# A change to a kernel

A Trainium2 kernel in Tile. Each change is traced through the code before it is run; then its result is given, and at the end why.

## The inputs

From the reference program:

~~~python
D_MODEL = 1024
BATCH = 1
SEQ = 256
DEPTH = 2
CHUNK = 64
EPS = 1e-6
POOL_WINDOWS = (2, 4, 8, 16)
POOL_GROUP = D_MODEL // 4
POOL_WIDTH = 4 * POOL_GROUP
SGU_LEN = 128
SGU_HEAD_DIM = 128
SGU_WIDTH = D_MODEL
SGU_HEADS = SGU_WIDTH // SGU_HEAD_DIM
GLA_HEADS = 4
GLA_KW = D_MODEL // 2
GLA_VW = D_MODEL
GLA_DK = GLA_KW // GLA_HEADS
GLA_DV = GLA_VW // GLA_HEADS
GLA_RANK = 16
GLA_TAU = 16.0
SB_HEAD_DIM = 128
SB_WIDTH = D_MODEL
SB_HEADS = SB_WIDTH // SB_HEAD_DIM
SB_QBLOCK = 128
EVEN_SIZES = (POOL_WIDTH, SGU_WIDTH, SGU_WIDTH, POOL_WIDTH + SGU_WIDTH)
ODD_SIZES = (GLA_KW, GLA_KW, GLA_VW, GLA_RANK, SB_WIDTH, SB_WIDTH, SB_WIDTH, GLA_VW + SB_WIDTH)
EVEN_IN = sum(EVEN_SIZES)
ODD_IN = sum(ODD_SIZES)
EVEN_MIX = POOL_WIDTH + SGU_WIDTH
ODD_MIX = GLA_VW + SB_WIDTH
N_EVEN = (DEPTH + 1) // 2
N_ODD = DEPTH // 2
DEPTH_2 = 1
MIX_WIDTH = D_MODEL
D_CONV = MIX_WIDTH // 2
D_SSM = MIX_WIDTH - D_CONV
CONV_HEAD_DIM = 64
CONV_HEADS = D_CONV // CONV_HEAD_DIM
def setup_inputs(seed=0):
    out = dict(first_inputs(seed))
    for name, value in second_inputs(seed + 1).items():
        if name != "x":
            out[name + "_2"] = value
    return out
def setup_inputs(seed=0):
    import zlib
    import numpy as np
    out = dict(_drawn_inputs(seed))
    spreads = {}
    factors = {'pool_scale': 4.191,
     'sgu_norm_g': 8.0,
     'sgu_b': 3.499,
     'gla_gate_b': 8.0,
     'gla_norm_g': 8.0,
     'ffn1_norm_2': 7.069,
     'lambda_re_2': 64.0,
     'lambda_im_2': 22.832,
     'log_dt_2': 26.8,
     'ssm_b_re_2': 32.608,
     'ssm_b_im_2': 33.008,
     'ssm_c_re_2': 34.808,
     'ssm_c_im_2': 32.248,
     'glu_b_2': 28.426,
     'out_norm_conv_2': 27.477,
     'out_norm_ssm_2': 24.925,
     'ffn2_norm_2': 8.0}
    for name, (base, spread) in spreads.items():
        noise = np.random.default_rng([zlib.crc32(name.encode()), seed]).standard_normal(out[name].shape)
        drawn = base * np.exp(spread * noise) if base else spread * noise
        out[name] = __import__('jax').numpy.asarray(drawn.astype(out[name].dtype))
    for name, factor in factors.items():
        out[name] = (out[name] * factor).astype(out[name].dtype)
    return out
~~~

## The kernel

This version passes the check below. Parts that the changes do not touch are left out, as marked.

~~~python
import math
from collections import deque
from contextlib import ExitStack
from itertools import chain
import numpy as np
import concourse.bass as bass
import concourse.tile as tile
from concourse import mybir
from concourse._compat import with_exitstack
F32 = mybir.dt.float32
F32R = mybir.dt.float32r
U32 = mybir.dt.uint32
# ... lines 13 to 16 left out
D = 1024
# ... lines 18 to 129 left out
def build(ctx, tc, I, out, dbg=None):
# ... lines 131 to 133 left out
    rawp = pool("rawp", 4)
# ... lines 135 to 146 left out
    V, A, P, PE = nc.vector, nc.scalar, nc.gpsimd, nc.tensor
# ... lines 148 to 165 left out
    c1, c2 = sil[:, 0:8], sil[:, 8:16]
# ... lines 167 to 171 left out
    class Clock:
        def __init__(self):
            self.n, self.due = 0, deque()
        def after(self, n, fn):
            self.due.append((self.n + n, fn))
        def run(self):
            later = deque()
            while self.due:
                at, fn = self.due.popleft()
                if at <= self.n:
                    fn()
                else:
                    later.append((at, fn))
            self.due = later
        def flush(self):
            while self.due:
                self.n += 1
                self.run()
    clock = Clock()
    after = clock.after
# ... lines 192 to 196 left out
    def silu(dst, src):
        A.activation(dst, src, AF.Silu)
        table[0] = None
    def split(dst_hi, dst_lo, src):
        A.activation(dst_hi, src, AF.Copy)
        V.tensor_tensor(dst_lo, src, dst_hi.bitcast(F32), ALU.subtract)
    class Stream:
        RAW, LIVE = 4, 4
        def __init__(self):
            self.items, self.raws, self.ready = [], deque(), deque()
            self.loaded = self.at = self.live = self.held = 0
            self.still = False
        def add(self, kind, src, use=None):
            self.items.append((kind, src, use))
        def load(self):
            while self.loaded < len(self.items) and len(self.raws) + self.held < self.RAW and not self.still:
                kind, src, _ = self.items[self.loaded]
# ... lines 214 to 216 left out
                raw = rawp.tile([128, 2048], F32, tag="raw", name="raw")
                if callable(src):
                    src(raw)
                else:
                    nc.sync.dma_start(raw, src)
                self.raws.append(raw)
                self.loaded += 1
        def one(self, defer=None):
            self.load()
            kind, src, use = self.items[self.at]
            self.at += 1
            if kind == "g":
                both = tuple(hp.tile([128, 2048], F32, tag=g, name=g) for g in ("hi", "lo"))
                for h in range(2):
                    src(both[h], h)
                self.ready.append(both)
# ... lines 233 to 235 left out
            if kind == "w":
                hi = hp.tile([128, 2048], F32R, tag="hi", name="hi")
                lo = hp.tile([128, 2048], F32R, tag="lo", name="lo")
                A.activation(hi, raw, AF.Copy)
                rest = lambda: V.tensor_tensor(lo, raw, hi.bitcast(F32), ALU.subtract)
                if defer is None:
                    rest()
                else:
                    defer.append(rest)
                    self.held += 1
                self.ready.append((hi, lo))
                self.live += 1
            elif kind == "f":
                self.ready.append(raw)
# ... lines 250 to 253 left out
        def tick(self, n, mods=True, defer=None):
            while n and self.at < len(self.items):
                self.load()
                kind = self.items[self.at][0]
                if not self.raws and kind != "g":
                    return
                if kind in "wg" and self.live >= self.LIVE or kind == "f" and self.held >= self.RAW or (
                        kind == "m" and not mods):
                    return
                n -= kind != "f"
                self.one(defer)
# ... lines 265 to 268 left out
        def done(self, n):
            self.live -= n
        def free(self, n):
            self.held -= n
            self.load()
    S = Stream()
    def block(release=0, units=1, mods=True):
        S.done(release)
        clock.run()
        if mods:
            next(side[0], None)
        S.tick(units, mods)
# ... lines 281 to 283 left out
    pending = deque()
# ... lines 285 to 287 left out
    def mod(kind, b, cv, bias, name, g=None, half=False, early=False):
        st = {}
        def use(u):
            def run(raw):
                if u == 0:
                    if not early:
                        settle(1)
                    st["acc"] = big([128, D], "macc") if early else accp.tile([128, D], F32, tag="acc", name="macc")
                acc = st["acc"]
                for jj in range(2):
                    j = 2 * u + jj
                    src = raw[:, jj * D:(jj + 1) * D]
                    if j == 0:
                        A.activation(acc, src, AF.Copy, scale=cv[:, 0:1])
                    else:
                        V.scalar_tensor_tensor(acc, src, cv[:, j:j + 1], acc, ALU.mult, ALU.add)
                if u == 3:
                    pending.append(final)
                    if not early:
                        after(4, lambda: settle(0 if pending and pending[0] is final else 1))
            return run
        def final():
            acc = st["acc"]
            if kind == "gate":
                G = bcp.tile([128, D], F32, tag="gate", name=f"G_{name}")
                for h in range(2):
# ... lines 314 to 319 left out
                    A.activation(G[:, c], ps, AF.Copy, scale=0.5 if half else 1.0)
# ... lines 321 to 353 left out
    for it in mod("S", 0, c1, "ada0_sc", "e", g="g0", early=True) + mod("H", 1, c1, "ada0_sh", "e", early=True):
# ... lines 355 to 367 left out
    weave(chunk_units(I["we"], range(6)) + [("f", I["poolw"][0], None)] + gate_order(I["we"], 6, I["weo"], EG),
          mod("S", 3, c1, "ada1_sc", "o", g="g1") + mod("H", 4, c1, "ada1_sh", "o")
          + mod("gate", 2, c1, "ada0_g", "e"), lead=4, trail=4)
    weave(chunk_units(I["wo"], range(10)) + gate_order(I["wo"], 10, I["woo"], OG),
          mod("S", 6, c2, "m_sc1", "f1", g="n_f1") + mod("H", 7, c2, "m_sh1", "f1")
          + mod("gate", 5, c1, "ada1_g", "o") + mod("gate", 8, c2, "m_g1", "f1", half=True)
# ... lines 374 to 396 left out
    def sumsq(src, ss):
        junk = tp.tile([128, D], F32, tag="xn", name="junk", bufs=1)
        A.activation(junk[:, 0:src.shape[-1]], src, AF.Square, accum_out=ss)
# ... lines 400 to 407 left out
        ps = [(alloc or aux)([128, 4, 128], "pT") for _ in range(2)]
# ... lines 409 to 420 left out
        PE.matmul(ps, lhsT=ah, rhs=bh, start=start, stop=False)
        PE.matmul(ps, lhsT=ah, rhs=bl, start=False, stop=False)
        PE.matmul(ps, lhsT=al, rhs=bh, start=False, stop=stop)
    def tok(us, t, wait=False, mid=None, mods=True, at=4):
        ps = mmt([128, 512], "ptok")
        ks = [(k, us[k // 4], slice((k % 4) * 512, (k % 4) * 512 + 512)) for k in range(8)]
        if wait:
            for k, (hi, _), c in ks:
                PE.matmul(ps, lhsT=xh[:, k, tslice(t)], rhs=hi[:, c], start=k == 0, stop=False)
                PE.matmul(ps, lhsT=xl[:, k, tslice(t)], rhs=hi[:, c], start=False, stop=False)
            for k, (_, lo), c in ks:
                PE.matmul(ps, lhsT=xh[:, k, tslice(t)], rhs=lo[:, c], start=False, stop=k == 7)
        else:
            for k, (hi, lo), c in ks:
                if k == at and mid is not None:
                    mid()
                if k == 4 and mid is None:
                    S.done(t)
                    S.tick(1, mods)
                mm3(ps, xh[:, k, tslice(t)], xl[:, k, tslice(t)], hi[:, c], lo[:, c], k == 0, k == 7)
        return ps
    class Chan:
        def __init__(self, us, q, wait=False):
            self.ps = mmt([128, 2, T], "pchan")
            self.todo = deque()
            for j in range(2):
                three = [[], [], []]
                for k in range(8):
                    hi, lo = us[k // 4]
                    o = (k % 4) * 512 + (2 * q + j) * 128
                    c = slice(o, o + 128)
                    for n, (a, b) in enumerate(((hi[:, c], xh), (hi[:, c], xl), (lo[:, c], xh))):
                        three[n].append((j, a, b[:, k, :]))
# ... lines 454 to 458 left out
        def run(self, n=16):
            for _ in range(min(3 * n, len(self.todo))):
                j, a, b, start, stop = self.todo.popleft()
                PE.matmul(self.ps[:, j, :], lhsT=a, rhs=b, start=start, stop=stop)
            return self.ps
    def chan(us, q):
        r = Chan(us, q)
        r.run(8)
        S.tick(1)
        return r.run(8)
    def first_two(post, mid=None):
        us = [S.take(2), None]
        post(0, 0, tok(us[0], 0, True))
        block(0, 0, mid is None)
        us[1] = S.take(2)
        post(1, 0, tok(us[1], 0, mid=mid))
        block(0, 0, mid is None)
        for j in range(2):
            post(j, 1, tok(us[j], 1, mods=j == 1 or mid is None))
            block(1, 1, j == 1 or mid is None)
    def by_token(post):
        us = S.take(2)
        for t in range(2):
            post(t, tok(us, t))
# ... lines 483 to 488 left out
    class Out:
# ... lines 490 to 492 left out
        def unit(self, t, u, yh, yl, last=False):
            hi, lo = u
            for k in range(2):
                for h in range(2):
                    c = slice(k * D + h * 512, k * D + h * 512 + 512)
                    mm3(self.acc[t][h], yh[:, k, :], yl[:, k, :], hi[:, c], lo[:, c], not self.started[t] and k == 0,
# ... lines 499 to 514 left out
        ps = aux([128, n, 128], "pyT")
# ... lines 516 to 527 left out
    def tail(op, parts, gname, nxt):
# ... lines 529 to 531 left out
        los = []
        S.tick(2, False)
        for t in range(2):
            for j, (u, y) in enumerate(parts):
# ... lines 536 to 538 left out
                if t == 1:
                    S.done(1)
                    if j < n - 2:
                        S.tick(1, False)
                    elif j == n - 2:
                        nxt.b(0)
                        S.tick(1, False, los)
            ss = op.finish(t, G)
            for lo in los:
                lo()
            S.free(len(los))
            nxt.a(t, ss)
            block(0, t, False)
    def gated(order, mix, gname, nxt, begin=None):
        ys = {}
        def gate_chunk(c):
            us = S.take(2)
            y_ = ys[c] = []
            for t in range(2):
                ps = tok(us, t)
# ... lines 559 to 562 left out
                y_.append((h, l))
# ... lines 564 to 579 left out
        for c in order[2:]:
            for j, u in enumerate(S.take(2)):
                k = slice(2 * j, 2 * j + 2)
                parts.append((u, [(h[:, k, :], l[:, k, :]) for h, l in ys[c]]))
# ... lines 584 to 588 left out
    def even(nxt_in, nxt):
# ... lines 590 to 597 left out
        def post_v(j, t, ps):
            A.activation(v[t][:, j * 512:j * 512 + 512], ps, AF.Copy)
# ... lines 600 to 619 left out
        for j in range(2):
            def post_u(t, ps):
                A.activation(u[t][:, j * 512:j * 512 + 512], ps, AF.Copy)
# ... lines 623 to 628 left out
        def pool1(gp):
            pTt = big([128, 4, T], "pT")
            for gg in range(2):
                g = 2 * gp + gg
                ps = bank([128, 2, T], "ppool")
                for ct in range(2):
                    cs = slice(g * 256 + ct * 128, g * 256 + ct * 128 + 128)
                    PE.matmul(ps[:, ct, 0:128], lhsT=a[0][:, cs], rhs=pt[:, 0, g, :], start=True, stop=True)
                    PE.matmul(ps[:, ct, 128:256], lhsT=a[1][:, cs], rhs=pt[:, 1, g, :], start=True, stop=False)
                    PE.matmul(ps[:, ct, 128:144], lhsT=a[0][:, cs], rhs=pc[:, g, :], start=False, stop=True)
                A.activation(pTt[:, gg * 2:gg * 2 + 2, :], ps, AF.Copy)
            after(1, lambda: pool2(gp, pTt))
        def pool2(gp, pTt):
            pw = st["pw"].rearrange("p (g k d) -> p g k d", g=4, k=2)
            for t in range(2):
                ps = bank([128, 2, 256], "pya")
                for gg in range(2):
                    for ct in range(2):
                        PE.matmul(ps[:, gg, :], lhsT=pTt[:, gg * 2 + ct, tslice(t)], rhs=pw[:, 2 * gp + gg, ct, :],
                                  start=ct == 0, stop=ct == 1)
                c = slice(gp * 512, gp * 512 + 512)
                V.tensor_tensor(a[t][:, c], ps.rearrange("p g d -> p (g d)"), psc[:, c], ALU.mult)
            if gp == 1:
                S.free(1)
        for j in range(2):
            def post_a(t, ps):
                A.activation(a[t][:, j * 512:j * 512 + 512], ps, AF.Copy)
# ... lines 656 to 662 left out
    def odd(nxt_in, nxt):
# ... lines 664 to 667 left out
        def post_v(j, t, ps):
            A.activation(v[t][:, j * 512:j * 512 + 512], ps, AF.Copy)
        first_two(post_v, nxt_in)
        ps = aux([16, T], "pglr")
        for k in range(8):
            mm3(ps, wgh[:, k, :], wgl[:, k, :], xh[:, k, :], xl[:, k, :], k == 0, k == 7)
        A.activation(glr, ps, AF.Copy)
        sq = [[None, None], [None, None]]
        def post_cm(w, hf):
            def post(q, ps):
                if q == 0:
                    sq[hf][w] = big([128, 4, T], "sqk")
                A.activation(sq[hf][w][:, 2 * q:2 * q + 2, :], ps, AF.Copy)
# ... lines 681 to 693 left out
        def decay2():
# ... lines 695 to 698 left out
            V.scalar_tensor_tensor(B, B, 0.0, l, ALU.min, ALU.subtract)
# ... lines 700 to 702 left out
        def decay3():
# ... lines 704 to 708 left out
            V.tensor_tensor(l4, B4[:, :, 63:64].to_broadcast([128, 16, 64]), B4, ALU.subtract)
# ... lines 710 to 735 left out
        def gla_att():
            q, kb, l, att = st["q"], st["kb"], st["l"], st["att"]
            ke = st["ke"] = [yp.tile([128, 4, 128], F32, tag=n, name="ke") for n in ("yh", "yl")]
            for t in range(2):
# ... lines 740 to 742 left out
                A.activation(ke[t], ps, AF.Copy)
# ... lines 744 to 750 left out
        def gla_state(hp_):
            ke = st["ke"]
            Sx = st["S"] = [t2([128, 2, 256], "state") for _ in range(3)]
            for n in range(3):
# ... lines 755 to 760 left out
                if n == 0:
                    A.activation(Sx[0], ps, AF.Copy)
# ... lines 763 to 804 left out
        def sb_z(i):
# ... lines 806 to 817 left out
            V.tensor_tensor(lb, lb, l, ALU.subtract)
# ... lines 819 to 831 left out
        def sb_out(i):
# ... lines 833 to 841 left out
            if h == 3:
                for t in range(2):
                    A.activation(sv[hf][:, t, :], po[hf][t].rearrange("p h d -> p (h d)"), AF.Copy)
        plan = deque([(None, None, 0), (None, 0, 1), (0, 1, 2), (1, 2, 3), (2, 3, None), (3, None, 4),
# ... lines 846 to 852 left out
        def post_sv(hf):
            def post(t, ps):
# ... lines 855 to 858 left out
                A.activation(sv[hf][:, t, :], ps, AF.Copy)
# ... lines 860 to 894 left out
    def reduce(E, dst, src, tmp):
        E.tensor_scalar(tmp, src, 1.0 / (2.0 * math.pi), MAGIC, ALU.mult, ALU.add)
        E.tensor_scalar(tmp, tmp, MAGIC, None, ALU.subtract)
        for j, c in enumerate((C1, C2, C3)):
            if E is P:
                q = ssm["tq"]
                E.tensor_scalar(q, tmp, -c, None, ALU.mult)
                E.tensor_tensor(dst, q, dst if j else src, ALU.add)
            else:
                E.scalar_tensor_tensor(dst, tmp, -c, dst if j else src, ALU.mult, ALU.add)
        E.tensor_scalar(dst, dst, 3.1415925, -3.1415925, ALU.min, ALU.max)
    def ssm_first():
        keep, work = big([128, D], "par"), big([128, D], "parw")
        at = [0]
        def tile_s(w=1):
            at[0] += w * G
            return work[:, (at[0] - w * G):at[0]]
# ... lines 912 to 921 left out
        A.activation(r8, a, AF.Exp, scale=8.0)
# ... lines 923 to 929 left out
        A.activation(em, a, AF.Tanh, scale=0.5)
        A.activation(s1, ph, AF.Sin)
        A.activation(s2, ph, AF.Sin, scale=0.5)
# ... lines 933 to 944 left out
        for m in (1, 2, 4):
            bc = lambda v: v[:, m:m + 1, :].to_broadcast([128, m, G])
            lo, hi = slice(1, 1 + m), slice(1 + m, 1 + 2 * m)
            w3 = tw.rearrange("p (d g) -> p d g", g=G)[:, 0:m, :]
            x3 = tx.rearrange("p (d g) -> p d g", g=G)[:, 0:m, :]
            mul(w3, pr3[:, lo, :], bc(pr3))
            mul(x3, pi3[:, lo, :], bc(pi3))
            P.tensor_tensor(pr3[:, hi, :], w3, x3, ALU.subtract)
            mul(w3, pr3[:, lo, :], bc(pi3))
            mul(x3, pi3[:, lo, :], bc(pr3))
# ... lines 955 to 958 left out
        P.tensor_tensor(nr, nr, oc, ALU.subtract)
# ... lines 960 to 964 left out
        P.tensor_tensor(fi, fi, tm, ALU.subtract)
# ... lines 966 to 995 left out
    def outer(dst, d0, nd, m1, p1, m2, p2, gs):
# ... lines 997 to 999 left out
        V.tensor_tensor(dst, a(m1), b(p1), ALU.mult)
        tt = (big if nd > 1 else t2)(sh, "ssm_t")
        V.tensor_tensor(tt, a(m2), b(p2), ALU.mult)
        V.tensor_tensor(dst, dst, tt, ALU.add)
# ... lines 1004 to 1007 left out
    def ssm_in():
# ... lines 1009 to 1019 left out
        o3 = lambda v: v.unsqueeze(2).to_broadcast([128, G, 16])
        V.tensor_tensor(Bs, Q1, o3(fr), ALU.mult)
        V.tensor_tensor(tt, Q2, o3(fis), ALU.mult)
        V.tensor_tensor(Bs, Bs, tt, ALU.add)
        V.tensor_tensor(Bw, Q2, o3(fr), ALU.mult)
        V.tensor_tensor(tt, Q1, o3(fis), ALU.mult)
        V.tensor_tensor(Bw, Bw, tt, ALU.subtract)
        ssm.update(par=par, pr=pr3, pi=pi3, Bs=Bs)
        dW = ssm["dW"] = dram.tile([2, 128, 2048], F32, name="dW")
        yield
        for gq in range(4):
            Wt = big([128, 8, 8, 16], "ssm_W")
            outer(Wt, 0, 8, Bs, pr3, Bw, pi3, slice(gq * 8, gq * 8 + 8))
            yield
            for q in range(2):
                ps = aux([128, 4, 128], "pWT")
                for j in range(4):
                    PE.transpose(ps[:, j, :], Wt[:, 4 * q + j].rearrange("p r c -> p (r c)"), ident)
                WT = t2([128, 512], "ssm_WT")
                A.activation(WT, ps.rearrange("p g s -> p (g s)"), AF.Copy)
                c = (gq % 2) * D + q * 512
                A.dma_start(dW[gq // 2][:, c:c + 512], WT)
    def ssm_out():
        pr3, pi3, Bs = ssm["pr"], ssm["pi"], ssm["Bs"]
        E = bc_pair(1)
        yield
        ef = E.rearrange("p f g c -> p (f g c)")
        V.tensor_scalar(ef, ef, col("nsg"), None, ALU.mult)
        E1, E2 = E[:, 0], E[:, 1]
        dV = ssm["dV"] = dram.tile([2, 128, 2048], F32, name="dV")
        dK = ssm["dK"] = dram.tile([16, 32, 128], F32, name="dK")
        yield
        last = None
        for gq in range(5):
            if gq < 4:
                vv, v0 = big([128, 8, 8, 16], "ssm_V"), t2([128, 8, 1, 16], "ssm_v0")
                gs = slice(gq * 8, gq * 8 + 8)
                outer(vv, 1, 8, E1, pr3, E2, pi3, gs)
                outer(v0, 0, 1, E1, pr3, E2, pi3, gs)
                c = (gq % 2) * D
                P.dma_start(dV[gq // 2][:, c:c + D], vv.rearrange("p g d c -> p (g d c)"))
            yield
            if gq < 4:
                for q in range(2):
                    ps = aux([16, 4, 128], "pK")
                    for j in range(4):
                        g = 4 * q + j
                        lh = Bs[:, gq * 8 + g, :]
                        PE.matmul(ps[:, j, 0:16], lhsT=lh, rhs=v0[:, g, 0, :], start=True, stop=True)
                        PE.matmul(ps[:, j, 16:128], lhsT=lh, rhs=vv[:, g, 0:7, :].rearrange("p d c -> p (d c)"),
                                  start=True, stop=True)
                    kk = t2([16, 4, 128], "kk")
                    A.activation(kk, ps, AF.Copy)
                    A.dma_start(dK[:, gq * 8 + 4 * q:gq * 8 + 4 * q + 4, :], kk)
            yield
        C_, S_, R = (big([128, G, 32], n) for n in ("rotC", "rotS", "R8"))
        for j, v in enumerate((C_, S_)):
            nc.sync.dma_start(v.rearrange("p g k -> p (g k)"), ssm["dC"][j])
        r8 = ssm["par"][:, 20 * G:21 * G]
        V.tensor_copy(R, r8.unsqueeze(2).to_broadcast([128, G, 32]))
        V.memset(R[:, :, 0:1], 0.0)
        ssm.update(C=C_, S=S_, R=R)
        yield
    def mixer(nxt_in, nxt):
        C_, S_, R = ssm["C"], ssm["S"], ssm["R"]
        f2 = lambda v: v.rearrange("p g k -> p (g k)")
        hs = lambda h: slice(h * 16, h * 16 + 16)
        cut = lambda w: w.rearrange("p (g s) -> p g s", s=128)
        dU = dram.tile([512, 8, 32], F32, name="dU")
        dY = dram.tile([512, 8, 32], F32, name="dY")
        u = big([128, 4, T], "u")
        b = big([128, 2, 512], "b")
        U2 = big([128, 32, 32], "U2")
        ur = [t2([128, 2, 8, 32], "ur") for _ in range(2)]
        def u_copy(ps):
            ut = t2([128, 512], "ut")
            A.activation(ut, ps, AF.Copy)
            return ut
        def u_turn(t, ut):
            ps = aux([128, 4, 128], "puT")
# ... lines 1100 to 1111 stand in the diff
            A.activation(u[:, :, tslice(t)], ps, AF.Copy)
        def u_back():
# ... lines 1114 to 1119 stand in the diff
        ub = S.take(2)
        after(0, lambda: u_turn(0, ut))
        A.activation(b[:, 0, :], tok(ub, 0, mid=nxt_in), AF.Copy)
        block(0, 0, False)
# ... lines 1124 to 1131 stand in the diff
        S.tick(4)
        cc = big([128, 4, T], "cc")
        def post_c(q, ps):
            A.activation(cc[:, 2 * q:2 * q + 2, :], ps, AF.Copy)
        post_c(0, Chan(uc, 0).run())
        bT = big([128, 4, T], "bT")
        for p in range(2):
            ps = aux([128, 2, T], "pbT")
            for j in range(2):
                for t in range(2):
                    c = (2 * p + j) * 128
                    PE.transpose(ps[:, j, tslice(t)], b[:, t, c:c + 128], ident)
            A.activation(bT[:, 2 * p:2 * p + 2, :], ps, AF.Copy)
        hb, gain = (cp.tile([128, 4], F32, name=n) for n in ("glu_hb", "gain_ssm"))
        V.tensor_scalar(hb, col("glu_b"), 0.5, None, ALU.mult)
        V.tensor_scalar(gain, col("on_ssm"), 0.25, None, ALU.mult)
        Bt = big([128, 32, 32], "Bt")
        ys = tp.tile([128, 32, 32], F32, tag="xn", name="ys", bufs=1)
        def groups(ps, w, rhs, n, between, cols=slice(0, 32)):
            for g in range(16):
                PE.matmul(ps[:, g, cols], lhsT=w[:, g, :], rhs=rhs(g), start=True, stop=True)
                if n and g % n == n - 1 and between:
                    between.popleft()()
        def rotate(h, op):
            ps = aux([128, 512], "pswap")
            PE.matmul(ps, lhsT=swap, rhs=f2(Bt[:, hs(h), :]), start=True, stop=True)
            tb = t2([128, 512], "tb")
            V.tensor_tensor(Bt[:, hs(h), :], Bt[:, hs(h), :], C_[:, hs(h), :], ALU.mult)
            V.tensor_tensor(tb, ps, f2(S_[:, hs(h), :]), ALU.mult)
            V.tensor_tensor(f2(Bt[:, hs(h), :]), f2(Bt[:, hs(h), :]), tb, op)
        def turn(h):
            rotate(h, ALU.add)
            V.tensor_tensor_scan(f2(Bt[:, hs(h), :]), f2(R[:, hs(h), :]), f2(Bt[:, hs(h), :]), 0.0, ALU.mult, ALU.add)
        def to_states(h, w, n, between):
            ps = bank([128, 16, 32], "pB")
            groups(ps, w, lambda g: U2[:, h * 16 + g, :], n, between)
            A.activation(Bt[:, hs(h), :], ps, AF.Copy)
        def taps(h, w, n, between):
            ps = bank([128, 16, 32], "pT")
            groups(ps, w, lambda g: U2[:, h * 16 + g, :], n, between)
            A.activation(ys[:, hs(h), :], ps, AF.Copy)
        def from_states(h, w, n, between):
            ps = bank([128, 16, 32], "pV")
            groups(ps, w, lambda g: Bt[:, h * 16 + g, 0:31], n, between, slice(1, 32))
            V.tensor_tensor(ys[:, hs(h), 1:32], ps[:, :, 1:32], ys[:, hs(h), 1:32], ALU.add)
            cs = slice(h * 256, h * 256 + 256)
            for s in range(8):
                nc.sync.dma_start(dY[cs, s, :].rearrange("(g c) k -> c g k", c=16), ys[s * 16:s * 16 + 16, hs(h), :])
            nc.sync.dma_start(y[:, 2 * h:2 * h + 2], dY[cs].rearrange("(q p) s k -> p q s k", p=128))
        wt = [cut(w) for w in S.take(2)]
# ... lines 1182 to 1201 stand in the diff
        rotate(1, ALU.subtract)
        taps(1, tz[1], 4, deque([step(v0)] * 4))
        S.done(1)
        mh, ml = ([yp.tile([128, 2, T], F32R, tag=g, name=g) for _ in range(2)] for g in ("yh", "yl"))
        def scaled(p, src, g, h_, l_):
            for j in range(2):
                A.activation(h_[p][:, j, :], src[:, 2 * p + j, :], AF.Copy, scale=g[:, 2 * p + j:2 * p + j + 1])
            def low():
                for j in range(2):
                    ct = 2 * p + j
                    V.scalar_tensor_tensor(l_[p][:, j, :], src[:, ct, :], g[:, ct:ct + 1], h_[p].bitcast(F32)[:, j, :],
                                           ALU.mult, ALU.subtract)
            return low
        def conv(p, ps):
            s = slice(2 * p, 2 * p + 2)
            V.tensor_tensor(cc[:, s, :], ps, cc[:, s, :], ALU.mult)
            yc = t2([128, 2, T], "yc")
            w = lambda i, j: col("conv_w", i * 4 + 2 * p + j)
            for j in range(2):
                A.activation(yc[:, j, :], cc[:, 2 * p + j, :], AF.Copy, scale=w(2, j))
            yield
            for j in range(2):
                ct = 2 * p + j
                V.scalar_tensor_tensor(yc[:, j, 1:T], cc[:, ct, 0:T - 1], w(1, j), yc[:, j, 1:T], ALU.mult, ALU.add)
                V.scalar_tensor_tensor(yc[:, j, 2:T], cc[:, ct, 0:T - 2], w(0, j), yc[:, j, 2:T], ALU.mult, ALU.add)
            V.tensor_tensor(cc[:, s, :], bT[:, s, :], yc, ALU.mult)
            low = scaled(p, cc, col("on_conv"), mh, ml)
            yield
            low()
            yield
        g1 = big([128, 4, T], "gelu")
        gh, gl = (bigp.tile([128, 4, T], F32R, tag="big", name=n) for n in ("gh", "gl"))
        def gelu(p):
            s = slice(2 * p, 2 * p + 2)
            for ct in (2 * p, 2 * p + 1):
                uu = u[:, ct, :].rearrange("p (k s) -> p k s", s=8)
                V.scalar_tensor_tensor(uu, uu, col("ssm_d", ct), y[:, ct].rearrange("p s k -> p k s"),
                                       ALU.mult, ALU.add)
            A.activation(g1[:, s, :], u[:, s, :], AF.Square, scale=math.sqrt(0.044715))
            yield
            V.scalar_tensor_tensor(g1[:, s, :], g1[:, s, :], 1.0, u[:, s, :], ALU.add, ALU.mult)
            A.activation(g1[:, s, :], g1[:, s, :], AF.Tanh, scale=math.sqrt(2.0 / math.pi))
            yield
            V.scalar_tensor_tensor(g1[:, s, :], g1[:, s, :], 1.0, u[:, s, :], ALU.add, ALU.mult)
            A.activation(gh[:, s, :], g1[:, s, :], AF.Copy)
            yield
            V.tensor_tensor(gl[:, s, :], g1[:, s, :], gh.bitcast(F32)[:, s, :], ALU.subtract)
            yield
        def squares(p, src, junk):
            junk.append(t2([128, 2, T], "junk3"))
            A.activation(junk[p], src[:, 2 * p:2 * p + 2, :], AF.Square)
        def half_norm(junk, n):
            ss = new_ss(2)
            ps = aux([128, 2], "pss")
            for t in range(2):
                for ct in range(4):
                    PE.matmul(ps[:, t:t + 1], lhsT=junk[ct // 2][:, ct % 2, tslice(t)], rhs=ones[:, 0:1],
                              start=ct == 0, stop=ct == 3)
            V.tensor_copy(ss[:, :, 0], ps)
            return rstd_of(ss, n)
        def unit(acc, t, u, k, h_, l_, mid=None):
            hi, lo = u
            for kk in range(2):
                for h in range(2):
                    c = slice(kk * D + h * 512, kk * D + h * 512 + 512)
                    ct = 2 * k + kk
                    mm3(acc[h], h_[k][:, kk, tslice(t)], l_[k][:, kk, tslice(t)], hi[:, c], lo[:, c], ct == 0, ct == 3)
                if kk == 0 and mid is not None:
                    mid()
        def finish(acc, t, r, ss=None):
            for h in range(2):
                c = slice(h * 512, h * 512 + 512)
                tmp = t2([128, 512], "otmp")
                V.scalar_tensor_tensor(tmp, acc[h], r[:, t:t + 1], mods["G_m"][:, c], ALU.mult, ALU.mult)
                V.tensor_tensor(x[t][:, c], x[t][:, c], tmp, ALU.add)
                if ss is not None:
                    sumsq(x[t][:, c], ss[:, :, h])
        def turns(a, b, order):
            for g in order:
                next(b if g == "b" else a)
        def both(order, **gens):
            for n in order:
                next(gens[n])
        def finish_conv(t):
            for h in range(2):
                c = slice(h * 512, h * 512 + 512)
                tmp = t2([128, 512], "otmp")
# ... lines 1289 to 1302 stand in the diff
        from_states(1, vt[1], 4, deque([step(v0)] * 3))
        S.done(1)
        both("cgcgc", g=ga, c=conv(0, v0.run()))
        lo_glu = later()
        ps = Chan(vu, 1).run()
        S.done(2)
        lo_glu()
        cb = conv(1, ps)
        both("gcg", g=gb, c=cb)
        lo_1 = later()
        both("gcgc", g=gb, c=cb)
        lo_1()
        S.tick(1)
        jc, js = [], []
        for p in range(2):
            squares(p, cc, jc)
        w0 = S.take(1)[0]
        ghi, glo = S.take(1)[0]
        pair = lambda: [bank([128, 512], f"acc{h}") for h in range(2)]
        ac = [pair() for _ in range(2)]
        for t in range(2):
            unit(ac[t], t, w0, 0, mh, ml)
        S.done(1)
        lo_3 = later()
        mh2, ml2 = ([bigp.tile([128, 2, T], F32R, tag="big", name=n) for _ in range(2)] for n in ("mh", "ml"))
        for p in range(2):
            ps = mmt([128, 2, T], "pglu")
            for j in range(2):
                ct = 2 * p + j
                for k in range(4):
                    c = slice(k * 512 + ct * 128, k * 512 + ct * 128 + 128)
                    mm3(ps[:, j, :], ghi[:, c], glo[:, c], gh[:, k, :], gl[:, k, :], k == 0, k == 3)
            for j in range(2):
                ct = 2 * p + j
                A.activation(u[:, ct, :], ps[:, j, :], AF.Tanh, scale=0.25, bias=hb[:, ct:ct + 1])
                V.scalar_tensor_tensor(g1[:, ct, :], u[:, ct, :], 1.0, g1[:, ct, :], ALU.add, ALU.mult)
            scaled(p, g1, gain, mh2, ml2)()
            squares(p, g1, js)
        S.done(1)
        w1 = S.take(1)[0]
        lo_3()
        S.tick(1)
        rc = half_norm(jc, 512)
        for t in range(2):
            unit(ac[t], t, w1, 1, mh, ml)
            finish_conv(t)
        S.done(1)
        ws = S.take(2)
        settle()
        st = {}
        def norm_g():
            st["rs"] = half_norm(js, 512 * 16)
        ag = [pair()]
        unit(ag[0], 0, ws[0], 0, mh2, ml2)
        unit(ag[0], 0, ws[1], 1, mh2, ml2, norm_g)
        ag.append(pair())
        lo_a = later()
        ss = new_ss(1, 2)
        finish(ag[0], 0, st["rs"], ss)
        lo_a()
        nxt.a(0, ss)
        lo_b = later()
        unit(ag[1], 1, ws[0], 0, mh2, ml2)
        S.done(1)
        unit(ag[1], 1, ws[1], 1, mh2, ml2)
        S.done(1)
        nxt.b(0)
        lo_b()
        ss = new_ss(1, 2)
        finish(ag[1], 1, st["rs"], ss)
        nxt.a(1, ss)
        S.tick(2, False)
        block(0, 0, False)
    ss0 = [new_ss(1, 1) for _ in range(2)]
    xps, adds = [], []
    for t in range(2):
        nc.sync.dma_start(x[t], I["x"][t])
    nc.sync.dma_start(cst, I["cst"])
    S.load()
    setup = ssm_first()
# ... lines 1383 to 1387 left out
    for n in range(8):
        S.one()
        if n in (0, 2):
# ... lines 1391 to 1394 left out
            xps.append(norm_b(xn, bank))
        if n == 4:
            adds.append(pending.popleft()())
    adds.append(pending.popleft()())
    for add in adds:
        add()
    los = []
    S.one(los)
    norm_c(0, xps[0], "e")
    S.one(los)
    for lo in los:
        lo()
    S.free(2)
    nc.sync.dma_start(wg, I["wglr"])
    norm_c(1, xps[1], "e")
    S.tick(2, False)
# ... lines 1411 to 1452 left out
    I = {
        k: nc.dram_tensor(f"in_{k}_dram", v.shape, mybir.dt.from_np(v.dtype), kind="ExternalInput").ap()
        for k, v in host.items()
    }
# ... lines 1457 to 1461 left out
~~~

## The check

Each version is built for the chip and then run in the instruction-level simulator with its race detector on. The run must end, and the outputs must be finite and agree with the reference within bounds. A version can fail by a data race, a semaphore race, a deadlock, NaN or inf, wrong values, a read of memory that it has not written, or a refusal by the build. The simulator fills memory that was never written with NaN and refuses most reads of bytes that still belong to an earlier tile. Tile gives a tile its slot at its first write; tiles of one tag take their slots in the order in which the code first writes them, while other ready work may be reordered; a deadlock over slots is found when the kernel is built.

## Change 1, to the kernel above

~~~diff
--- before.py
+++ after.py
@@ -1100,12 +1100,8 @@
             for ct in range(4):
                 PE.transpose(ps[:, ct, :], ut[:, ct * 128:ct * 128 + 128], ident)
             for ct in range(4):
-                dst = ur[ct // 2][:, ct % 2, :, t * 16:t * 16 + 16]
-                src = ps[:, ct, :].rearrange("p (k s) -> p s k", s=8)
-                if ct % 2:
-                    A.activation(dst, src, AF.Copy)
-                else:
-                    V.tensor_copy(dst, src)
+                V.tensor_copy(ur[ct // 2][:, ct % 2, :, t * 16:t * 16 + 16],
+                              ps[:, ct, :].rearrange("p (k s) -> p s k", s=8))
             if t == 1:
                 for p in range(2):
                     nc.sync.dma_start(dU.rearrange("(q p) s k -> p q s k", p=128)[:, 2 * p:2 * p + 2], ur[p])
@@ -1114,6 +1110,14 @@
             for r in range(8):
                 nc.sync.dma_start(U2[r * 16:r * 16 + 16], dU[:, 7 - r, :].rearrange("(g c) k -> c g k", c=16))
             S.still = False
+        def later():
+            los = []
+            S.tick(1, False, los)
+            def run():
+                for lo in los:
+                    lo()
+                S.free(len(los))
+            return run
         us = S.take(2)
         ut = u_copy(tok(us, 0, True))
         block(0, 0, False)
@@ -1124,8 +1128,8 @@
         S.still = True
         ut1 = u_copy(tok(us, 1))
         S.done(1)
-        S.tick(1)
-        A.activation(b[:, 1, :], tok(ub, 1, mid=lambda: u_turn(1, ut1), at=2), AF.Copy)
+        lo_c = later()
+        A.activation(b[:, 1, :], tok(ub, 1, mid=lambda: (u_turn(1, ut1), lo_c()), at=2), AF.Copy)
         u_back()
         S.done(2)
         uc = S.take(2)
@@ -1182,20 +1186,24 @@
         tz = [cut(w) for w in S.take(1)[0]]
         vt = [cut(w) for w in S.take(1)[0]]
         c1 = Chan(uc, 1)
-        c1.run(10)
         step = lambda ch, n=1: lambda: ch.run(n)
-        to_states(0, wt[0], 3, deque([step(c1)] * 4 + [step(c1, 2)]))
-        post_c(1, c1.run())
-        S.done(2)
+        to_states(0, wt[0], 2, deque([step(c1)] * 6 + [step(c1, 2)] * 2))
         S.free(1)
         lo_v = []
-        S.tick(2, False, lo_v)
-        to_states(1, wt[1], 8, deque([lambda: (turn(0), lo_v[0]())]))
+        def c_done():
+            post_c(1, c1.run())
+            S.done(2)
+            lo_v.append(later())
+        to_states(1, wt[1], 2, deque([step(c1, 2), step(c1, 2), c_done, lambda: turn(0)]))
         S.free(1)
+        lo_v.append(later())
         vu = S.take(2)
         v0 = Chan(vu, 0, True)
-        between = [lambda: (rotate(0, ALU.subtract), lo_v[1]()), step(v0), lambda: turn(1), step(v0, 2), step(v0, 2)]
-        taps(0, tz[0], 3, deque(between))
+        def back():
+            rotate(0, ALU.subtract)
+            for lo in lo_v:
+                lo()
+        taps(0, tz[0], 3, deque([back, step(v0), lambda: turn(1), step(v0), step(v0, 2)]))
         S.free(2)
         y = big([128, 4, 8, 32], "yss")
         from_states(0, vt[0], 4, deque([step(v0)] * 4))
@@ -1289,14 +1297,6 @@
                 A.activation(tmp, ac[t][h], AF.Copy, scale=rc[:, t:t + 1])
                 P.tensor_tensor(tmp, tmp, mods["G_m"][:, c], ALU.mult)
                 P.tensor_tensor(x[t][:, c], x[t][:, c], tmp, ALU.add)
-        def later():
-            los = []
-            S.tick(1, False, los)
-            def run():
-                for lo in los:
-                    lo()
-                S.free(len(los))
-            return run
         ga, gb = gelu(0), gelu(1)
         S.tick(1)
         both("gg", g=ga)
~~~

### Trace

1. The diff, hunk by hunk.
- Hunk 1, `u_turn`: all four PSUM-to-`ur` copies go to VectorE; before, odd `ct` went to ScalarE. It touches `ps` ("puT") and `ur[0..1]`.
- Hunk 2: `later()` is defined earlier in `mixer`, with the same body.
- Hunk 3: `S.tick(1)` becomes `lo_c = later()`, and `lo_c()` runs in `mid` after `u_turn(1, ut1)`. It touches tags "raw", "hi", "lo" and the counter `held`.
- Hunk 4: `c1`'s matmuls are spread over both `to_states` calls; `post_c(1, ...)`, `S.done(2)`, `turn(0)` and two deferred conversions move; `to_states(1, ...)` now has `n` = 2 and a deque of 4; the steps of `v0` change.
- Hunk 5: the old definition of `later` is removed.

2. Hunk 1. `ps` is `[128, 4, 128]` fp32: 512 × 4 = 2048 bytes, one bank. `src` is `[128, 8, 16]` after "p (k s) -> p s k" with s=8; `dst` is `ur[ct // 2][:, ct % 2, :, t*16:t*16+16]`, also `[128, 8, 16]`. For t = 0, 1 and ct = 0..3 all of `ur[0]` and `ur[1]` is covered, as in the old indices. VectorE reads one fp32 PSUM input and writes fp32 SBUF, which is legal. The ScalarE copy into `u[:, :, tslice(t)]` still reads the same bank; the Trainium skill, "PSUM — Partial Sum Buffer", states that two engines on one bank and quadrant collide even when both read, and Tile serializes such pairs within the tile `ps`. The hunk leaves fewer such pairs than before.

3. Hunks 2 and 5. `later` uses only `S`, which exists before `mixer`. Its first use, `lo_c = later()`, now follows the definition, and the uses near the end (`lo_glu`, `lo_1`, `lo_3`, `lo_a`, `lo_b`) see the same name. No instruction or wait goes with the removed block.

4. Hunk 3. `S.tick(1, False, los)` converts one unit: `A.activation(hi, raw, AF.Copy)` is issued, the `lo` subtract goes to `los`, and `held` rises by 1. Is that `lo` written before a read? `tok(ub, 1, mid=..., at=2)` reads only `ub`, taken earlier, and calls `mid()` once at `k == 2`. So `lo_c()` issues the subtract before `uc = S.take(2)` hands the unit out. `S.free(len(los))` returns `held` to its former value; its `self.load()` issues nothing because `S.still` is True until `u_back()` clears it. If the next item is of kind "m", `mods=False` makes `tick` return with `los` empty and `S.free(0)` is harmless; `take`, which would then convert the unit, is left out. Is the order of first writes in tag "lo" kept? With `mid` given, `tok` does not tick, so no other `lo` is written in between.

5. Hunk 4, the count of `c1`. `Chan` queues 2 × 8 × 3 = 48 matmuls, and `run(n)` pops `min(3 * n, len(self.todo))`, so 16 units in all. Old code: 10 + 4 + 2 = 16. New code: the first `to_states` gives 6 × 1 + 2 × 2 = 10 units, the second gives 2 + 2 = 14, and `c1.run()` in `c_done` pops the last 6 matmuls before `post_c(1, ...)` reads the bank. `S.done(2)` follows that last read of `uc`. The accumulation is complete when copied.

6. The pops in `groups`. The line is `if n and g % n == n - 1 and between: between.popleft()()`. First call, `n` = 2: the test holds at g = 1, 3, ..., 15, eight times, and the deque has 6 + 2 = 8 entries; all run. Second call, `n` = 2, deque of 4: g = 1 runs `step(c1, 2)`, g = 3 runs `step(c1, 2)`, g = 5 runs `c_done`, g = 7 runs `turn(0)`. At g = 9 the deque is empty. Does `popleft` raise there? The clause `and between` is false for an empty deque, so g = 9..15 only issue matmuls. `turn(0)` lands at g = 7, the same trip as with the old `n` = 8.

7. Do the interleaved groups clear each other's written-bits? Each matmul into "pB" has `start=True, stop=True` on its own 32 columns, and "pB" is 16 × 32 × 4 = 2048 bytes, a full bank. `c1.ps` is `[128, 2, T]` with T = 256: 2048 bytes, another live tile and so another bank. A `start` on "pB" clears bits in its own bank only, so `c1`'s open group keeps adding.

8. PSUM slots. `c1.ps` ("pchan", from `mmt`) now lives until g = 5 of the second `to_states`. The next `mmt` tile is `v0 = Chan(vu, 0, True)`, first written after `back`, which follows `post_c(1, ...)`. "pB" comes from `bank` and "pswap" from `aux`; the definitions of the three allocators are left out. In the printed order, "pswap" of `turn(0)` is written at g = 7, after `c1.ps` is read at g = 5. The second "pB" is first written while `c1.ps` is live, a pairing of one "pB" with `c1.ps`; the first "pB" is released by its copy to `Bt[:, hs(0), :]`, which waits on nothing later.

9. The stream counters. Old order: `done(2)`, `free(1)`, `tick(2)` deferred, `free(1)`, `free(2)`. New order: `free(1)`, `done(2)`, `tick(1)` deferred (held +1), `free(1)`, `tick(1)` deferred (held +1), in `back` two `S.free(1)`, then the unchanged `S.free(2)`. The two runners add two decrements, so the sum must be redone. Over this stretch the old code has +2 − 1 − 1 − 2 = −2; the new code has +2 − 1 − 1 − 2 − 2 = −4. The holdings at entry come from `wt`, and the line that raises `held` for kind "f" is left out. Both versions free the two `wt` holdings with the two `S.free(1)`. The old `S.free(2)` after `taps(0, ...)` matched the two deferred `lo_v` units, whose bare lambdas did not free. In the new code `run()` frees them already, so `held` ends 2 lower than in the passing code.

10. Following that count. `load` tests `len(self.raws) + self.held < self.RAW` with RAW = 4 and `rawp = pool("rawp", 4)`. With `held` at −2, up to 6 raw tiles are issued against 4 slots. At `S.free(2)` the queue holds at most 4 raws, and `load` issues two more `nc.sync.dma_start(raw, src)`. Raw 5 needs the slot of raw 1, released only when raw 1 is converted by a later tick.

11. Does the wait close a cycle? The sync queue also carries the `dY` and `y` DMAs of `from_states(0, ...)`, written just after. If the waiting raw load only stands aside as unready work, those DMAs may be reordered ahead of it. Conversions need "hi"/"lo" slots, bounded by `LIVE`, freed by matmuls that in `mixer` depend on `y` through `gelu`; none reads raw 5 or 6 before its own conversion, which comes in code after that of raw 1. Raw tiles are first written in code order, and each release depends on ScalarE and VectorE instructions that need only earlier raws. Later "f" items keep a raw longer, with `self.held >= self.RAW` loosened by 2; the item lists after `mixer` are left out. No cycle follows from the printed dataflow, given that other ready work may pass a load that waits for its slot.

12. `v0` and its `lo` halves. `back` runs at g = 2 of `taps(0, ...)`, before the first `step(v0)` at g = 5, so both subtracts precede every read. Units of `v0`: 4 here, then 4 + 4 + 3 = 15, and `v0.run()` pops the last 3 matmuls before `conv(0, ...)`.

13. Weighing. Operands, counts and read order close. The one defect is `held` running 2 low, which over-issues raw loads: the riskiest new access is the fifth `nc.sync.dma_start(raw, src)`, and `rawp.tile([128, 2048], F32, tag="raw", name="raw")` makes it wait for a released slot, so no data is overwritten. A slot deadlock at build is possible but not shown by the printed lines. The forecast is a pass, with a deadlock as the main risk.

Verdict before the run: it passes the check (chance of passing: 57 in 100).

### Result

The version deadlocked.

~~~text
DeadlockException: Deadlock detected!
Tile raw_5886 (needed by I-5887, InstDMACopy from kernel.py::221) is waiting for a slot of tag 'raw' (without tag= or offset=, a tile's tag is its name) of pool 'rawp' (bufs=4); all of that tag's slots are held by raw_5829, raw_5846, raw_5849, raw_5884.
If the tiles on a line above must be live at the same time, raise bufs= for their tag or give some of them another tag.
  line 1458, in kernel: with tile.TileContext(nc) as tc:
~~~

## Trying a fix

Step 9 found it: both runners in `lo_v` free their units, so `S.free(2)` after `taps(0, ...)` is surplus. The consecutive loads raw_5884 and raw_5886 fit that call; raw_5886 is beyond the four `rawp` slots. Only that line must go; no other printed `later()` runner is freed twice.

~~~diff
--- before.py
+++ after.py
@@ -1205,5 +1205,4 @@
                 lo()
         taps(0, tz[0], 3, deque([back, step(v0), lambda: turn(1), step(v0), step(v0, 2)]))
-        S.free(2)
         y = big([128, 4, 8, 32], "yss")
         from_states(0, vt[0], 4, deque([step(v0)] * 4))
~~~

Over this stretch `held` again sums to +2 − 1 − 1 − 2 = −2, so waiting raws plus held ones stay within RAW = 4, and later loads come only as raws are popped. The deferred subtracts and their order stay as they were. The remaining risk is a fault hidden so far: PSUM slots while `c1.ps` lives longer, or the left-out item lists. The printed lines show neither, so a pass is likely. Chance of passing: 88 in 100.

The patched version passed the check.

The pass confirms that the surplus `S.free(2)` was the fault; the cycle behind the wait stays unproven, and the patched version was not run on a chip. The patch cures the fault and gives up none of the change's overlap. Keeping `S.free(2)` and letting `back` run both subtracts without `S.free` would serve too. "later loads come only as raws are popped" is false: `free` lowers `held` and calls `load` as well.

## Why change 1 failed

The rule comes from the code: `load` issues raw loads while `len(self.raws) + self.held < self.RAW`, and RAW = 4 equals the size of `rawp`. The bound holds only if no rise of `held` is freed more than once; a rise that is never freed leaves the stream one load short. Before the change the bare calls `lo_v[0]()` and `lo_v[1]()` freed nothing, and `S.free(2)` after `taps(0, ...)` balanced `S.tick(2, False, lo_v)`.

The message names the waiting raw tile and the four tiles that hold the slots, but not the rest of the cycle. Likely the waiting load stands on the sync queue ahead of the `dY` and `y` DMAs of `from_states`, while a conversion that would free its slot comes in code after the `gelu` work that reads `y`; no run tested this.

On a chip. The build stops while the instructions are being ordered, so no program exists and nothing reaches a chip.

The trace in hindsight. Steps 9 and 10 found the fault: −4 against −2, and up to six raw tiles for four slots. Both recount correctly.

Step 11 went wrong: "No cycle follows from the printed dataflow, given that other ready work may pass a load that waits for its slot." It rested on an assumption that it did not check. Two of the pieces were printed: `nc.sync.dma_start(raw, src)` shares the sync queue with the `dY` and `y` DMAs, and the later conversions (`lo_glu = later()`, `lo_1 = later()`) come in code after work on `y`; what keeps each queue in the written order is in the lines left out. Its claim that the "hi"/"lo" slots are freed by matmuls that depend on `y` through `gelu` is also too wide: the matmuls on `tz`, `vt` and `vu` free such slots and read nothing derived from `y`.

Step 13 then relied on the slot wait, which prevents an overwrite, not a deadlock. It did name the deadlock as the main risk, but a broken bound equal to the pool size should have made that the forecast. The pass with only `S.free(2)` removed bears out the operand, count and PSUM checks of steps 2 to 8 and 12 as far as this check reaches.

To carry over. When a change moves deferred work to a helper that releases its own count, pair every increment of the counter with exactly one release and look for a release left behind. Where that counter bounds live tiles to the pool's `bufs`, rank a surplus release as a likely slot deadlock at build, not as a harmless wait.
